# A change to a kernel

A Trainium2 kernel in raw Bass for eight cores. Each change is traced through the code before it is run; then its result is given, and at the end why.

## The inputs

From the reference program:

~~~python
D_MODEL = 2048
BATCH = 4
SEQ = 4096
DEPTH = 2
GRID_W = 64
CTX_LEN = 256
HEAD_DIM = 128
AXIS_DIM = HEAD_DIM // 2
ATT_Q_HEADS = 12
ATT_KV_HEADS = 4
ATT_GROUPS = ATT_Q_HEADS // ATT_KV_HEADS
ATT_WIDTH = ATT_Q_HEADS * HEAD_DIM
KV_WIDTH = ATT_KV_HEADS * HEAD_DIM
AUX_WIDTH = D_MODEL - ATT_WIDTH
AUX_GROUPS = 4
AUX_GROUP_DIM = AUX_WIDTH // AUX_GROUPS
CONV_WIDTH = 3
POOL_WINDOWS = (2, 4, 8, 16)
WINDOW = 128
Q_BLOCK = 128
BAND = Q_BLOCK + 2 * WINDOW
ROPE_THETA = 10000.0
FFN_HIDDEN = -(-8 * D_MODEL // (3 * 256)) * 256
N_MOD = 6
EPS = 1e-6
NEG_INF = -1e30
ATT_SCALE = HEAD_DIM ** -0.5
IN_WIDTHS_AB = (ATT_WIDTH, KV_WIDTH, KV_WIDTH, AUX_WIDTH, AUX_WIDTH, AUX_WIDTH)
IN_WIDTHS_CD = (ATT_WIDTH, KV_WIDTH, KV_WIDTH, AUX_WIDTH)
kernel_name = "hybrid_prefix_dit_block"
def setup_inputs(seed: int = 0) -> dict:
    key = jax.random.key(seed)
    keys = iter(jax.random.split(key, 64))
    f32 = jnp.float32
    def nrm(shape, scale):
        return jax.random.normal(next(keys), shape, f32) * scale
    def gain(n):
        return jnp.ones((n,), f32) + nrm((n,), 0.02)
    d_in_ab = sum(IN_WIDTHS_AB)
    d_in_cd = sum(IN_WIDTHS_CD)
    inp = {}
    inp['x'] = nrm((BATCH, SEQ, D_MODEL), 1.0)
    inp['c'] = nrm((BATCH, D_MODEL), 1.0)
    inp['ctx'] = nrm((BATCH, CTX_LEN, D_MODEL), 1.0)
    inp['c_ctx'] = nrm((D_MODEL,), 1.0)
    inp['l0_norm1_g'] = gain(D_MODEL)
    inp['l0_w_mod'] = nrm((D_MODEL, N_MOD * D_MODEL), 0.5 * D_MODEL ** -0.5)
    inp['l0_b_mod'] = nrm((N_MOD * D_MODEL,), 0.02)
    inp['l0_w_in'] = nrm((D_MODEL, d_in_ab), D_MODEL ** -0.5)
    inp['l0_q_norm_g'] = gain(HEAD_DIM)
    inp['l0_k_norm_g'] = gain(HEAD_DIM)
    inp['l0_conv_w'] = nrm((CONV_WIDTH, AUX_WIDTH), CONV_WIDTH ** -0.5)
    inp['l0_w_out'] = nrm((D_MODEL, D_MODEL), D_MODEL ** -0.5)
    inp['l0_norm2_g'] = gain(D_MODEL)
    inp['l0_w_gate'] = nrm((D_MODEL, FFN_HIDDEN), D_MODEL ** -0.5)
    inp['l0_w_up'] = nrm((D_MODEL, FFN_HIDDEN), D_MODEL ** -0.5)
    inp['l0_w_down'] = nrm((FFN_HIDDEN, D_MODEL), FFN_HIDDEN ** -0.5)
    inp['l1_norm1_g'] = gain(D_MODEL)
    inp['l1_w_mod'] = nrm((D_MODEL, N_MOD * D_MODEL), 0.5 * D_MODEL ** -0.5)
    inp['l1_b_mod'] = nrm((N_MOD * D_MODEL,), 0.02)
    inp['l1_w_in'] = nrm((D_MODEL, d_in_cd), D_MODEL ** -0.5)
    inp['l1_q_norm_g'] = gain(HEAD_DIM)
    inp['l1_k_norm_g'] = gain(HEAD_DIM)
    inp['l1_sink'] = nrm((ATT_Q_HEADS,), 0.5)
    inp['l1_pool_w'] = nrm((AUX_GROUPS, AUX_GROUP_DIM, AUX_GROUP_DIM), AUX_GROUP_DIM ** -0.5)
    inp['l1_pool_scale'] = gain(AUX_WIDTH)
    inp['l1_w_out'] = nrm((D_MODEL, D_MODEL), D_MODEL ** -0.5)
    inp['l1_norm2_g'] = gain(D_MODEL)
    inp['l1_w_gate'] = nrm((D_MODEL, FFN_HIDDEN), D_MODEL ** -0.5)
    inp['l1_w_up'] = nrm((D_MODEL, FFN_HIDDEN), D_MODEL ** -0.5)
    inp['l1_w_down'] = nrm((FFN_HIDDEN, D_MODEL), FFN_HIDDEN ** -0.5)
    inp['final_norm_g'] = gain(D_MODEL)
    return inp
~~~

## The kernel

This version passes the check below. Parts that the changes do not touch are left out, as marked.

~~~python
import numpy as np
from collections import deque
import concourse.bass as bass
import concourse.mybir as mybir
from concourse.bass_utils import run_bass_kernel_spmd
F32 = mybir.dt.float32
BF16 = mybir.dt.bfloat16
AF = mybir.ActivationFunctionType
ALU = mybir.AluOpType
D = 2048
KD = 16
S = 4096
# ... lines 13 to 49 left out
class Slot:
    __slots__ = ("name", "w", "rs", "const", "lo", "hi", "over", "wt", "ws")
    def __init__(self, name):
# ... lines 53 to 56 left out
        self.lo = self.hi = None
# ... lines 58 to 60 left out
class Sched:
# ... lines 62 to 83 left out
    def _deps(self, eng, reads, writes):
        for s in reads:
            for o in s.over:
                assert o.wt <= s.wt, ("stale read", s.name, o.name)
# ... lines 88 to 114 left out
    def _flush(self, reads, writes):
# ... lines 116 to 128 left out
        for _ in range(k):
            _, a = self.held.popleft()
# ... lines 131 to 165 left out
    def emit(self):
# ... lines 167 to 176 left out
        with nc.Block() as block:
            @block.tensor
            def _(e):
                run(qs["pe"], e)
            @block.scalar
            def _(e):
                run(qs["act"], e)
            @block.vector
            def _(e):
                run(qs["dve"], e)
            @block.gpsimd
            def _(e):
                run(qs["pool"], e)
            @block.sync
            def _(e):
# ... lines 192 to 219 left out
def build_program():
# ... lines 221 to 229 left out
    for l in range(2):
        W.append(dict(
# ... lines 232 to 240 left out
        return nc.dram_tensor(name, shape, dt, kind="Internal").ap()
    kT_d = [dscr("kT0", [NKV, 128, NALL], BF16), dscr("kT1", [NKV, 128, NT], BF16)]
    v_d = [dscr("v0", [NKV, 128, NKT, 128], BF16), dscr("v1", [NKV, 128, NT // 128, 128], BF16)]
    q_d = [dscr("q0", [NQH, 128, NT], BF16), dscr("q1", [NQH, 128, 2048], BF16)]
    aux_d = dscr("aux", [4, 128, NT], BF16)
    u_d = dscr("ud", [128, 17, 512], BF16)
    hT_d = dscr("hT", [KD, 128, NT], F32)
    hn_d = dscr("hn", [KD, 128, NT], BF16)
    xn_d = dscr("xn1", [KD, 128, NT], BF16)
    ARENA = 53208
    arena = nc.alloc_sbuf_tensor("arena", [128, ARENA], F32)
    slots = []
    class Region:
        def __init__(self, at):
            self.at = at
        def take(self, name, words, parts=1):
            at = self.at
            self.at += words * parts
            assert self.at <= ARENA, (name, self.at)
            ss = []
            for i in range(parts):
                s = Slot(f"{name}{i}")
                s.lo, s.hi = at + i * words, at + (i + 1) * words
                for o in slots:
                    if o.lo < s.hi and s.lo < o.hi:
                        s.over.append(o)
                        o.over.append(s)
                ss.append(s)
            slots.extend(ss)
            return arena[:, at:at + words * parts], ss
    def bf(ap):
        return ap.bitcast(BF16)
    def v3(ap, a):
        return ap.rearrange("p (a b) -> p a b", a=a)
    R = Region(0)
    cb, (s_cb,) = R.take("cb", NCB // 2)
    cb = bf(cb)
    vecs, (s_vecs,) = R.take("vecs", NV)
    dvc, (s_dvc,) = R.take("dvc", 36)
    dvm, s_dvm = R.take("dvm", 32, 12)
    scvp, (s_scvp,) = R.take("scvp", 256)
    scvp = v3(bf(scvp), 16)
    mst, (s_mst,) = R.take("mst", 512)
    one32, (s_one32,) = R.take("one32", 128)
    NRING = 3
    ringa, s_ring = R.take("ring", 4096, NRING)
    ring = [bf(ringa[:, 4096 * i:4096 * (i + 1)]) for i in range(NRING)]
    s_quad = [[[[Slot(f"quad{i}{w}{a}{b}") for b in range(2)] for a in range(2)] for w in range(2)]
              for i in range(NRING)]
    BASE = R.at
    R = Region(BASE)
    xnA, s_xnA = [], []
    for b in range(5):
        a, (s_,) = R.take(f"xnA{b}", 16 * XPAD[b] // 2)
        xnA.append(v3(bf(a), 16))
        s_xnA.append(s_)
    p1 = R.at
    XG, s_XG = R.take("XG", 1024, 9)
    XG = [XG[:, 1024 * i:1024 * (i + 1)] for i in range(9)]
    p2 = R.at
    R2 = Region(p1)
    csA, s_csA = R2.take("csA", NT, 2)
    p3 = R2.at
    zb, (s_zall,) = R2.take("zb", 2440)
    gcS, s_gcS = R2.take("gcS", 512, 2)
    gcS = [gcS[:, 512 * i:512 * i + 512] for i in range(2)]
    cvt, (s_cvt,) = R2.take("cvt", 512)
    assert R2.at <= p2
    def tset(R, spec, pre=""):
        o = {}
        for nm, k, w, h in spec:
            a, s = R.take(pre + nm, w, k)
            o[nm] = [a[:, w * i:w * (i + 1)] for i in range(k)]
            if h:
                o[nm] = [bf(x) for x in o[nm]]
            o["s_" + nm] = s
        return o
    RA = Region(p2)
    TA = tset(RA, (("ko", 2, 256, 1), ("vb", 2, 256, 1), ("rs", 1, 512, 0), ("ta", 2, 512, 0), ("sqn", 5, 256, 1),
                   ("cs1", 4, 512, 0), ("tr", 1, 512, 0), ("tk", 2, 512, 0), ("t5", 1, 512, 0), ("sqh", 2, 256, 1),
# ... lines 321 to 326 stand in the diff
        return ([bf(x) for x in o] if half else o), s
    assert p1 - BASE == 19488 and p3 - BASE == 24352 and p2 - BASE == 28704
    (kv1,), (s_kv1,) = place(0, "kv1", 4352, 1, True)
    (kv0,), (s_kv0,) = place(19488, "kv0", 4352, 1, True)
    kvb, s_kvb = [kv0, kv1], [s_kv0, s_kv1]
    qa, s_qa = [None, None], [None, None]
    for i, off in ((0, 29216), (1, 4352)):
        a, s_qa[i] = Region(BASE + off).take(f"qa{i}_", 256, 16)
        qa[i] = v3(bf(a), 16)
    hnst, s_hnst = place(8448, "hnst", 1024, 2, True)
    hnst = [v3(x, 4) for x in hnst]
    a, s_Xb = Region(BASE + 10496).take("Xb", 512, 16)
    Xb = v3(a, 16)
    TBs = tset(Region(BASE + 24352), (("tA", 2, 512, 0), ("rs", 1, 512, 0), ("ta", 2, 512, 0), ("sq", 2, 512, 0),
                                         ("acc", 1, 512, 0)))
    pls, s_pls = place(28448, "pls", 256, 2, True)
    Pb, s_P = place(33312, "P", 512, 4, True)
    psw, s_psw = place(35360, "psw", 512, 2, True)
    psv, s_psv = place(36384, "psv", 512, 1, True)
    pso, s_pso = place(36896, "pso", 256, 3, True)
    a, s_Pw = Region(BASE + 33312).take("Pw", 256, 10)
    Pw = [bf(a[:, 1280 * i:1280 * (i + 1)]) for i in range(2)]
    (pwa,), (s_pwa,) = place(35872, "pwa", 512, 1, True)
    (pwf,), (s_pwf,) = place(36384, "pwf", 256, 1, True)
    pws, s_pws = place(36640, "pws", 256, 2, True)
    (kc1, vc1), (s_kc1, s_vc1) = place(0, "kc1", 512, 2, True)
    kc1, vc1 = v3(kc1, 4), v3(vc1, 4)
    kw, vw, s_kw, s_vw = [], [], [], []
    for i, off in enumerate((21024, 1024)):
        (x, y), (sx_, sy_) = place(off, f"kw{i}", 1536, 2, True)
        kw.append(v3(x, 4))
        vw.append(v3(y, 4))
        s_kw.append(sx_)
        s_vw.append(sy_)
    (ub,), (s_ub,) = place(19488, "ub", 6 * 256, 1, True)
    ub = v3(ub, 6)
    class FSet:
        def __init__(self, pre, T, hn, X, aT, S, tmp, hb, sqf):
            self.T, H = T, T // 2
            self.H = H
            def many(nm, w, offs, half=False):
                o, ss = [], []
                for i, off in enumerate(offs):
                    (x,), (y,) = place(off, f"{pre}{nm}{i}_", w, 1, half)
                    o.append(x)
                    ss.append(y)
                return o, ss
            self.hn, self.s_hn = many("hn", T, hn, True)
            self.hn = [v3(x, 2) for x in self.hn]
            self.X, self.s_X = many("X", H, X, True)
            self.X = [v3(x, 2) for x in self.X]
            self.aT, self.s_aT = many("aT", H, aT, True)
            self.S, self.s_S = many("S", 512, S, True)
            self.S = [v3(x, 8) for x in self.S]
            self.N = H if H <= 512 else H // 2
            self.tmp, self.s_tmp = many("t", self.N, tmp)
            self.hb, self.s_hb = many("hb", T, hb)
            self.sqf, self.s_sqf = many("sqf", sqf[0], sqf[1:])
    def run_(at, w, n):
        return [at + w * i for i in range(n)]
    FA = FSet("A", 1280, run_(4480, 1280, 3) + run_(19328, 1280, 3) + run_(0, 1280, 2),
              run_(2560, 640, 3) + [18688, 23168] + run_(33440, 640, 6) + [28448],
              [24448, 27008, 27648] + run_(10880, 640, 12) + [25088, 25728, 26368] + run_(8320, 640, 4),
              run_(29408, 512, 6), [33120, 37280, 23808, 24128, 32480, 32800, 29088],
              run_(29088, 1280, 3), [428, 23872, 32928])
    FB = FSet("B", 1152, run_(4032, 1152, 3) + run_(18688, 1152, 3) + run_(0, 1152, 2),
              run_(2304, 576, 3) + [7488] + run_(22144, 576, 3) + run_(34720, 576, 5),
              run_(8352, 576, 17) + run_(24160, 576, 5),
              run_(29312, 512, 6), [27896, 28448, 28736, 23872, 32384, 8064, 29024],
              run_(28448, 1152, 4), [428, 18144, 27040])
    FC = FSet("C", 1024, run_(4608, 1024, 3) + run_(19200, 1024, 3) + run_(0, 1024, 2),
              run_(2048, 512, 5) + [7680, 18688] + run_(22272, 512, 4) + [33312],
              [26912, 27424, 24352, 24864] + run_(10496, 512, 16) + run_(8448, 512, 2),
              run_(29216, 512, 6), run_(33824, 512, 7),
              run_(29216, 1024, 4), [512, 25376, 25888])
    (accA,), (s_accA,) = place(33440, "accA", 1280)
    (accB,), (s_accB,) = place(33440, "accB", 1152)
    (accC,), (s_accC,) = place(27936, "accC", 1024)
    accl, s_accl = place(25376, "accl", 512, 3)
    (rsB,), (s_rsB,) = place(24096, "rsB", 1152)
# ... lines 407 to 427 left out
    for tb in range(2):
        a, b_ = Region(BASE + 28704 + 2560 * tb).take(f"cs2{tb}_", 1280, 2)
        cs2.append(a)
        s_cs2.append(b_)
    RT = tset(Region(BASE + 33824), (("tr", 2, 512, 0), ("tk", 3, 512, 0), ("t5", 1, 512, 0), ("kn", 3, 256, 1)))
    RT.update(tset(Region(BASE + 2560), (("sqh", 2, 256, 1), ("ko", 4, 256, 1))))
    RT.update(tset(Region(BASE + 23328), (("vb", 3, 256, 1),)))
# ... lines 435 to 443 left out
    class WStream:
# ... lines 445 to 447 left out
        def reset(self):
            self.loaded = self.used = 0
            self.free = list(range(NRING))
            self.slot = {}
        def pump(self):
            while self.loaded < len(self.items) and self.free:
# ... lines 454 to 456 left out
                j, _, n = src.shape
# ... lines 458 to 461 left out
        def take(self, src):
            if sc.plan:
                self.items.append(src)
                return 0
            u = self.used
            self.used += 1
            self.pump()
            assert u < self.loaded, "ring too short for what is held"
            return self.slot.pop(u)
# ... lines 471 to 485 left out
    def mcol(l, j, p, c=0, n=1):
        o = (l * 6 + p) * 32 + j * 16 + c
        return dvm[:, o:o + n]
    def s_mod(l, p):
        return s_dvm[l * 6 + p]
    def mm(e, out, lhsT, rhs, start, stop):
        return e.matmul(out, lhsT=lhsT, rhs=rhs, start=start, stop=stop)
    def mod_gen(l, p, bk=7):
        for t in range(4):
            u = ws.take(W[l]["mod"][4 * p + t])
            wt = w16(u)
            wb = banks[bk]
            def f1(e, wt=wt, wb=wb):
                for kk in range(4):
                    for g in range(4):
                        k = 4 * kk + g
                        ins = mm(e, wb[32 * g:32 * g + 32, :], scvp[:, k, :], wt[:, k, :], kk == 0, kk == 3)
                return ins
            sc.op("pe", f1, reads=[s_ring[u], s_scvp], writes=[s_bank[bk]])
            ws.release(u)
            sc.op("act", lambda e, wb=wb: e.activation(out=mst[:, :], in_=wb[:, :], func=AF.Copy),
                  reads=[s_bank[bk]], writes=[s_mst])
            yield
            def f2(e, wb=wb):
                for cc in range(4):
                    ins = mm(e, wb[:, 2 * cc:2 * cc + 2], mst[:, 128 * cc:128 * cc + 128], vcol(V_SEL, 2), True, True)
                return ins
            sc.op("pe", f2, reads=[s_mst, s_vecs], writes=[s_bank[bk]])
            mv = wb[:, 0:8].rearrange("p (c j) -> p c j", j=2)
            for j in range(2):
                o = mcol(l, j, p, 4 * t, 4)
                sc.op("dve", lambda e, j=j, o=o, mv=mv, t=t: e.tensor_tensor(
                    out=o, in0=mv[:, :, j], in1=vcol(V_BM[l] + 16 * p + 4 * t, 4), op=ALU.add),
                    reads=[s_bank[bk], s_vecs], writes=[s_mod(l, p)])
                if p in (1, 4):
                    gc = (V_G1[l] if p == 1 else V_G2[l]) + 4 * t
                    sc.op("dve", lambda e, o=o: e.tensor_scalar(
                        out=o, in0=o, scalar1=1.0, scalar2=float(np.sqrt(D)), op0=ALU.add, op1=ALU.mult),
                        reads=[s_mod(l, p)], writes=[s_mod(l, p)])
                    sc.op("dve", lambda e, o=o, gc=gc: e.tensor_tensor(
                        out=o, in0=o, in1=vcol(gc, 4), op=ALU.mult),
                        reads=[s_mod(l, p), s_vecs], writes=[s_mod(l, p)])
            yield
    def paced(gen, cost):
        for _ in gen:
            yield cost
    def sq_gen(n, srcs, sq, s_sq, bk, lag):
        m = len(sq)
        assert m > lag
        for c in range(KD + lag):
            if c < KD:
                src, s_src = srcs(c)
                i = c % m
                if c % 2 == 0:
                    sc.op("act", lambda e, i=i, src=src: e.activation(out=sq[i][:, 0:n], in_=src, func=AF.Square),
                          reads=[s_src], writes=[s_sq[i]])
                else:
                    sc.op("dve", lambda e, i=i, src=src: e.tensor_tensor(out=sq[i][:, 0:n], in0=src, in1=src,
                                                                         op=ALU.mult),
                          reads=[s_src], writes=[s_sq[i]])
            d = c - lag
            if d >= 0:
                sc.op("pe", lambda e, d=d: mm(e, banks[bk][:, 0:n], ones, sq[d % m][:, 0:n], d == 0, d == KD - 1),
                      reads=[s_sq[d % m], s_cb], writes=[s_bank[bk]])
            if c < KD or c % 2 == 1:
                yield
    def rstd(n, bk, dst, s_dst):
        sc.op("act", lambda e: e.activation(out=dst, in_=banks[bk][:, 0:n], func=AF.Ln, bias=dcol(DC_CD), scale=1.0),
              reads=[s_bank[bk], s_dvc], writes=[s_dst])
        sc.op("act", lambda e: e.activation(out=dst, in_=dst, func=AF.Exp, scale=-0.5),
              reads=[s_dst], writes=[s_dst])
    def apply1(l, ps_, c, segs, src, s_src, rs, s_rs, ta, s_ta):
        for (lo, hi, j) in segs:
            sc.op("dve", lambda e, lo=lo, hi=hi, j=j: e.scalar_tensor_tensor(
                out=ta[:, lo:hi], in0=src[:, lo:hi], scalar=mcol(l, j, ps_, c), in1=rs[:, lo:hi],
                op0=ALU.mult, op1=ALU.mult), reads=[s_src, s_mod(l, ps_), s_rs], writes=[s_ta])
    def apply2(l, pb_, c, segs, ta, s_ta, dst, s_dst):
        for (lo, hi, j) in segs:
            sc.op("act", lambda e, lo=lo, hi=hi, j=j: e.activation(
                out=dst[:, lo:hi], in_=ta[:, lo:hi], func=AF.Identity, bias=mcol(l, j, pb_, c), scale=1.0),
# ... lines 566 to 586 stand in the diff
        for i in range(max(len(a), len(b))):
            o += a[i:i + 1] + b[i:i + 1]
        return o
    hcount = [0]
    vcount = [0]
    bcount = [0]
    NPB, SBK, RBK = 5, 5, 6
    def next_bank():
        b = bcount[0] % NPB
        bcount[0] += 1
        return b
    def ix(T, nm, i):
        j = i % len(T[nm])
        return T[nm][j], T["s_" + nm][j]
    def head_item(u, cc, T, src, s_src, c0, n, gcol, cs, s_cs, store, first=False, last=False, wsrc=None, post=None):
        h = hcount[0]
        hcount[0] += 1
        pbk = []
        sq, s_sq = ix(T, "sqh", h)
        tr, s_tr = ix(T, "tr", h)
        tk, s_tk = ix(T, "tk", h)
        kn, s_kn = ix(T, "kn", h)
        ko, s_ko = ix(T, "ko", h)
        t5, s_t5 = ix(T, "t5", h)
        def proj():
            pbk.append(next_bank())
            pb = pbk[0]
            if first:
                u[0] = ws.take(wsrc)
            wt = w16(u[0])
            def f(e):
                for k in range(KD):
                    ins = mm(e, banks[pb][:, 0:n], wt[:, k, cc * 128:cc * 128 + 128], src[:, k, c0:c0 + n],
                             k == 0, k == KD - 1)
                return ins
            sc.op("pe", f, reads=[s_ring[u[0]]] + s_src, writes=[s_bank[pb]])
            if last:
                ws.release(u[0])
        def s1():
            pb = pbk[0]
            sc.op("act", lambda e: e.activation(out=sq[:, 0:n], in_=banks[pb][:, 0:n], func=AF.Square),
                  reads=[s_bank[pb]], writes=[s_sq])
# ... lines 629 to 634 stand in the diff
            sc.op("act", lambda e: e.activation(out=tr[:, 0:n], in_=tr[:, 0:n], func=AF.Exp, scale=-0.5),
                  reads=[s_tr], writes=[s_tr])
        def s2b():
            pb = pbk[0]
            sc.op("dve", lambda e: e.scalar_tensor_tensor(
                out=tk[:, 0:n], in0=banks[pb][:, 0:n], scalar=dcol(gcol), in1=tr[:, 0:n], op0=ALU.mult, op1=ALU.mult),
                reads=[s_bank[pb], s_dvc, s_tr], writes=[s_tk])
        def s3():
            sc.op("act", lambda e: e.activation(out=kn[:, 0:n], in_=tk[:, 0:n], func=AF.Copy),
                  reads=[s_tk], writes=[s_kn])
# ... lines 645 to 650 stand in the diff
                  reads=[s_bank[RBK], s_cs[1]], writes=[s_t5])
            sc.op("dve", lambda e: e.tensor_tensor(out=ko[:, 0:n], in0=tk[:, 0:n], in1=t5[:, 0:n], op=ALU.add),
                  reads=[s_tk, s_t5], writes=[s_ko])
            dst, dsl = store
# ... lines 655 to 661 stand in the diff
        bk = []
        vb, s_vb = ix(T, "vb", v)
        def proj():
            bk.append(next_bank())
            if first:
                u[0] = ws.take(wsrc)
            wt = w16(u[0])
            def f(e):
                for k in range(KD):
                    ins = mm(e, banks[bk[0]][:, :], src[:, k, c0:c0 + 128], wt[:, k, :], k == 0, k == KD - 1)
                return ins
            sc.op("pe", f, reads=[s_ring[u[0]]] + s_src, writes=[s_bank[bk[0]]])
            if last:
                ws.release(u[0])
        def s1():
            sc.op("act", lambda e: e.activation(out=vb[:, :], in_=banks[bk[0]][:, :], func=AF.Copy),
                  reads=[s_bank[bk[0]]], writes=[s_vb])
            dst, dsl, heads = store
            sc.late("sp", dst, v3(vb, 4) if heads else vb[:, :], f"{s_vb.name}", [s_vb], [dsl])
            if post:
                post()
        return dict(proj=proj, s1=s1)
    def vstore(l, t):
        return (v_d[l][:, :, t, :].rearrange("h p d -> p h d"), sd(f"v{l}_{t}"), True)
    order0 = [5, 6, 7, 8, 0, 1, 2, 3, 4]
    def segs0(b):
        return [(0, 128, 0), (128, 384, 1), (384, 385, 0)] if b == 4 else [(0, XBLK[b][1], 0)]
    def load_x(i, g):
        b = order0[i]
        n = XPAD[b]
        r = (8 * i + g) % 9
        sc.dma("sp", XG[r][:, 0:2 * n], xB[b][g // 2][:, (g % 2) * 2 * n:(g % 2 + 1) * 2 * n], key=f"XG{r}",
               writes=[s_XG[r]])
    def load_cs1(i):
        if i < 9:
            a, n = XBLK[order0[i]]
            for t in range(2):
                k = 2 * (i % 2) + t
                sc.dma("sp", TA["cs1"][k][:, 0:n], rope[t, :, a:a + n], key=f"cs1{k}", writes=[TA["s_cs1"][k]])
    def norm0_gen(i):
        b = order0[i]
        tgt = i if b > 4 else b
        n = 385 if b == 4 else XBLK[b][1]
        np_ = XPAD[b]
# ... lines 706 to 712 stand in the diff
        if i == 0:
            for c in range(KD):
                src, ss = xc(c)
                apply1(0, 1, c, segs0(b), src, ss, TA["rs"][0], TA["s_rs"][0], src, ss)
            for t in range(4):
                yield
                for c in range(4 * t, 4 * t + 4):
                    apply2(0, 0, c, segs0(b), *xc(c), xnA[tgt][:, c, :], s_xnA[tgt])
                    if c % 2 == 1 and c < 15:
                        load_x(1, c // 2 + 1)
            load_x(2, 0)
            return
        for c in range(KD + 1):
            if c < KD:
                src, ss = xc(c)
                apply1(0, 1, c, segs0(b), src, ss, TA["rs"][0], TA["s_rs"][0], *ix(TA, "ta", c))
            if c > 0:
                apply2(0, 0, c - 1, segs0(b), *ix(TA, "ta", c - 1), xnA[tgt][:, c - 1, :], s_xnA[tgt])
            if i + 1 < 9 and c % 2 == 1 and c < 15:
                load_x(i + 1, c // 2 + 1)
            yield
        if i + 2 < 9:
            load_x(i + 2, 0)
    def load_csA():
        for t in range(2):
            sc.dma("sp", csA[:, NT * t:NT * (t + 1)], rope[t, :, 0:NT], key=f"csA{t}", writes=[s_csA[t]])
    def stage_a0(side):
        for g in range(8):
            load_x(0, g)
        load_x(1, 0)
        n0 = norm0_gen(0)
        for k, _ in enumerate(mod_gen(0, 1, bk=6)):
            for _ in range(2 if k < 7 else 5):
                next(n0)
        next(n0)
        for k, _ in enumerate(mod_gen(0, 0, bk=6)):
            if k % 2 == 1:
                next(n0, None)
            if k == 3:
                load_cs1(0)
        load_cs1(1)
        uk, uv = [0], [0]
        items = []
        for i, b in enumerate(order0):
            a, n = XBLK[b]
            tgt = i if b > 4 else b
            def pre(i=i):
                side.drain()
                if i + 1 < 9:
                    side.add(norm0_gen(i + 1))
                else:
                    load_csA()
            ki, vi = [], []
            cs = TA["cs1"][2 * (i % 2):2 * (i % 2) + 2]
            s_cs = TA["s_cs1"][2 * (i % 2):2 * (i % 2) + 2]
            for h in range(NKV):
                it = head_item(uk, h, TA, xnA[tgt], [s_xnA[tgt]], 0, n, DC_QG + 1,
                               (cs[0][:, 0:n], cs[1][:, 0:n]), s_cs,
                               (kT_d[0][h, :, a:a + n], sd(f"kT0_{h}_{b}")),
                               first=(i == 0 and h == 0), last=(i == 8 and h == 3), wsrc=W[0]["win"][3],
                               post=(lambda i=i: load_cs1(i + 2)) if h == 3 else None)
                if h == 0:
                    it["pre"] = pre
                ki.append(it)
            nt = n // 128
            for t in range(nt):
                vi.append(tok_item(uv, TA, xnA[tgt], [s_xnA[tgt]], t * 128, vstore(0, a // 128 + t),
                                   first=(i == 0 and t == 0), last=(i == 8 and t == nt - 1), wsrc=W[0]["win"][4]))
            items += zip_items(ki, vi) if i else ki + vi
        side.weave(pipe(items), 1.35)
        side.drain()
        items = []
        for t in range(3):
            u = [0]
            for hh in range(4):
                for b in range(5):
                    a, n = QBLK[b]
                    h = 4 * t + hh
                    items.append(head_item(u, hh, TQ, xnA[b], [s_xnA[b]], 0, n, DC_QG,
                                           (csA[:, a:a + n], csA[:, NT + a:NT + a + n]), s_csA,
                                           (q_d[0][h, :, a:a + n], sd(f"q0_{b}")),
                                           first=(hh == 0 and b == 0), last=(hh == 3 and b == 4),
                                           wsrc=W[0]["win"][t]))
        nq = len(items)
        conv_items(items)
        items[nq + 6]["pre"] = lambda: stage_b0(side, 0)
        for _ in pipe(items):
            pass
    def conv_items(items):
        zseg = {4: [(0, 128, 2049), (128, 384, 2179), (384, 385, 2177)]}
        cnt = [0, 0]
        u = [0]
        def aproj(c, which, b, first, last):
            bk = []
            cnt[0] += 1
            n = QBLK[b][1] + (1 if b == 4 and which else 0)
            def f():
                bk.append(next_bank())
                if first:
                    u[0] = ws.take(waux[c])
                    if c == 0:
                        sc.op("dve", lambda e: e.memset(zb[:, :], 0.0), writes=[s_zall])
                wt = w16(u[0], 384)
                o = (1, 2, 0)[which - 1] * 128 if which else 0
                def g(e):
                    for k in range(KD):
                        ins = mm(e, banks[bk[0]][:, 0:n], wt[:, k, o:o + 128], xnA[b][:, k, 0:n], k == 0, k == KD - 1)
                    return ins
                sc.op("pe", g, reads=[s_ring[u[0]], s_xnA[b]], writes=[s_bank[bk[0]]])
                if last:
                    ws.release(u[0])
            return f, bk, n
        def zcols(b):
            return zseg.get(b, [(0, 512, 1 + 512 * b)])
        for c in range(4):
            def gcu(b, c=c):
# ... lines 829 to 833 left out
                items.append(dict(proj=f, s1=A1))
                f2, bk2, n2 = aproj(c, 2, b, False, False)
                def A2():
                    for (lo, hi, zc) in zcols(b):
                        sc.op("dve", lambda e, lo=lo, hi=hi, zc=zc: e.tensor_tensor(
                            out=zb[:, zc:zc + hi - lo], in0=banks[bk2[0]][:, lo:hi], in1=gcS[gi][:, lo:hi], op=ALU.mult),
                            reads=[s_bank[bk2[0]], s_gcS[gi]], writes=[s_zall])
                items.append(dict(proj=f2, s1=A2))
            def gb(b, c=c):
# ... lines 843 to 846 left out
                def A():
                    cw = V_CONV + 3 * c
                    for (lo, hi, zc) in zcols(b)[:2]:
                        m = hi - lo
                        o = cvt[:, lo:hi]
# ... lines 852 to 858 left out
                    ko, sko = ix(TA, "ko", p)
# ... lines 860 to 863 left out
                items.append(dict(proj=f, s1=A))
# ... lines 865 to 869 left out
    def attn_gen(units, gs, S, O, DB):
# ... lines 871 to 908 left out
        for ui, wl in where.items():
            out = []
            m = units[ui]["N"]
            gl = sorted({g for g, _ in wl})
            assert all(len(groups[g]) == 2 and groups[g][0][0] == groups[g][1][0] for g in gl)
# ... lines 914 to 1034 left out
        assert not dq and not later
    def band_gen(units, S, O, DB):
        NU, LA = len(units), len(S) - 1
        def qk(si):
            un = units[si // 5]
            bk = S[si % len(S)]
            def f(e):
                for (k, lo, hi) in un["qk"][si % 5]:
                    ins = mm(e, banks[bk][:, lo:hi], k, un["q"][:, lo:hi], True, True)
# ... lines 1044 to 1073 left out
        def pv(h, j):
# ... lines 1075 to 1078 left out
            def f(e):
                for (v, lo, hi) in un["pv"][k]:
                    ins = e.matmul(banks[ob][:, lo:hi], lhsT=v, rhs=p[:, lo:hi], start=j == 0, stop=j == 4,
# ... lines 1082 to 1099 left out
        for h, un in enumerate(units):
            for at, f in un["hooks"]:
                hooks.setdefault(max(5 * h + at, 0), []).append(f)
# ... lines 1103 to 1128 left out
    def load_qa(l, b, part=None):
        a, n = QBLK[b]
        i = (b + l) % 2
        qrd = [sd(f"q0_{b}")] if l == 0 else [sd(f"q1x_{t}_{si}") for t in range(2) for si, (x, y) in enumerate(SPL0[t])
# ... lines 1133 to 1139 left out
    def hslots(a, n, tag):
        return [sd(f"h{tag}_{t}_{c}") for t in range(2) for c in range(KD)
# ... lines 1142 to 1152 left out
    def hn_store(l, b, d):
        a, n = QBLK[b]
        h = (d // 4) % 2
        sc.late("act", hn_d[d - 3:d + 1, :, a:a + n].rearrange("c p n -> p c n"), hnst[h][:, :, 0:n],
                f"hnst{h}", [s_hnst[h]], [sd(f"hn{l}_{b}")], 6)
# ... lines 1158 to 1172 left out
    def wout_gen(l, b, nblk, F, hook=None, cost=0.7, last=False):
# ... lines 1174 to 1194 left out
        for t in range(4):
            u = ws.take(W[l]["wout"][t])
            wt = w16(u)
            for c in range(4):
                dch = 4 * t + c
                bk = F[dch % len(F)]
                if last and t == 0 and c == 0:
                    for c_ in range(4):
                        def f0(e, wt=wt, c=c_, bk=F[c_]):
                            for k in list(range(8)) + list(range(12, 16)):
# ... lines 1205 to 1239 left out
                for (lo, hi, j) in oseg(b):
                    sc.op("dve", lambda e, dch=dch, lo=lo, hi=hi, j=j, bk=bk: e.scalar_tensor_tensor(
                        out=Xb[:, dch, lo:hi], in0=banks[bk][:, lo:hi], scalar=mcol(l, j, 2, dch),
                        in1=Xb[:, dch, lo:hi], op0=ALU.mult, op1=ALU.add),
                        reads=[s_bank[bk], s_mod(l, 2), s_Xb[dch]], writes=[s_Xb[dch]])
                if c == 3:
                    sc.late("sp", hT_d[4 * t:4 * t + 4, :, a:a + n].rearrange("c p n -> p c n"),
                            Xb[:, 4 * t:4 * t + 4, 0:n], f"hs{t}", s_Xb[4 * t:4 * t + 4], [sd(f"hm{l}_{b}")], 60)
# ... lines 1248 to 1262 left out
    def wout_last(side, l, b, nblk):
        load_hn(l, 0, (6, 7))
        xs = xsum_gen(l, 0)
        for k, _ in enumerate(wout_gen(l, b, nblk, (0, 1, 2, 3), None, 2.0, True)):
            if k >= 20:
                next(xs, None)
        for _ in xs:
            pass
        side.add(norm2_gen(l, b, nblk, 2.0))
    def stage_b0(side, step=1):
        kvl = [(b, g) for b in range(5) for g in range(NKV)]
        def kv_load(k):
# ... lines 1275 to 1278 left out
            sc.dma("sp", kvb[i][:, 0:NALL], kT_d[0][g], key=f"kv{i}k",
                   reads=[sd(f"kT0_{g}_{x}") for x in range(9)], writes=[s_kvb[i]])
# ... lines 1281 to 1290 left out
        for b in range(5):
# ... lines 1292 to 1294 left out
            for g in range(NKV):
# ... lines 1296 to 1301 left out
                if b < 4:
                    for h in range(3 * g, 3 * g + 3):
                        new.append(dict(q=q[:, h, 0:n], qs=[s_qa[b % 2][h]], N=n, tiles=tiles, kvs=kvs,
                                        out=q[:, h, 0:n], outs=[s_qa[b % 2][h]], hook=hook if h == 3 * g else None))
                else:
                    sl = s_qa[b % 2][3 * g:3 * g + 3]
                    new.append(dict(q=q[:, 3 * g:3 * g + 3, 0:128], qs=sl, N=384, a=3, tiles=tiles, kvs=kvs,
                                    out=q[:, 3 * g:3 * g + 3, 0:128], outs=sl, hook=hook))
                    for h in range(3 * g, 3 * g + 3):
                        new.append(dict(q=q[:, h, 128:384], qs=[s_qa[b % 2][h]], N=256, tiles=tiles[17:19],
# ... lines 1312 to 1342 left out
    def load_ub(b):
        if b < 4:
            j0, lo, hi = win(b)
            sc.dma("sp", ub[:, 0:hi - lo + 1, :], u_d[:, lo:hi + 1, :], key="ub",
                   reads=[sd(f"u_{t}") for t in range(lo, hi + 1)], writes=[s_ub])
    def kw_load(b):
        if b < 4:
            i = b % 2
            j0, lo, hi = win(b)
            nb = hi - lo + 1
            sc.dma("sp", kw[i][:, :, 0:128 * nb], kT_d[1][:, :, 128 * lo:128 * (hi + 1)].rearrange("g p n -> p g n"),
                   key=f"kw{i}", reads=[sd("kT1_0")] + ([sd("kT1_1")] if b > 1 else []), writes=[s_kw[i]])
            sc.dma("sp", vw[i][:, :, 0:128 * nb].rearrange("p g (t d) -> p g t d", d=128),
                   v_d[1][:, :, lo:hi + 1, :].rearrange("g p t d -> p g t d"), key=f"vw{i}",
                   reads=[sd(f"v1_{t}") for t in range(lo, hi + 1)], writes=[s_vw[i]])
    def stage_b1(side):
        def pool_gen(b, F=(6, 7)):
            j0, lo, hi = win(b)
            i = (b + 1) % 2
            for g in range(4):
                b0, b1 = F[g % 2], F[(g + 1) % 2]
                def f(e, g=g, b0=b0):
                    for qt in range(4):
                        jt = j0 + qt
                        rels = [r for r in (-1, 0, 1) if lo <= jt + r <= hi]
# ... lines 1368 to 1389 left out
        for b in range(4):
            i = b % 2
            j0, lo, hi = win(b)
            q = qa[1 - i]
            for h in range(NQH):
# ... lines 1395 to 1416 left out
                units.append(dict(q=q[:, h, :], s_q=s_qa[1 - i][h], lo=0 if j0 else 128, qk=parts(kt, kc1),
# ... lines 1418 to 1427 left out
    def ffn_qbs(l, tb):
        c0, T, _ = ffn_dims(l, tb)
        return [b for b in range(5 if l == 0 else 4) if QBLK[b][0] < c0 + T and c0 < QBLK[b][0] + QBLK[b][1]]
    def load_hn(l, tb, gs):
        c0, T, _ = ffn_dims(l, tb)
        fs = FT[l][tb]
        for g in gs:
            sc.dma("sp", fs.hn[g], hn_d[2 * g:2 * g + 2, :, c0:c0 + T].rearrange("c p n -> p c n"),
                   key=f"hn{g}", reads=[sd(f"hn{l}_{b}") for b in ffn_qbs(l, tb)], writes=[fs.s_hn[g]])
# ... lines 1437 to 1454 left out
    def ffn_gen(l, tb, loads, after=None):
# ... lines 1456 to 1469 left out
        def load_res(k):
            if k < 2 * KD:
                si, d = k // KD, k % KD
                a, b = spl[si]
                sc.dma("sp", hres[k], hT_d[d, :, c0 + a:c0 + b], key=f"hres{k % 8}", reads=[sd(f"hp{l}_{tb}_{d}")],
# ... lines 1475 to 1493 left out
        def unit(u, wh, ui, f0, sums):
# ... lines 1495 to 1527 left out
            def extra(at):
                for f in sums.get(at, ()):
# ... lines 1530 to 1566 left out
        def gate_up(half):
            nu = H // N
            us_ = [ws.take(W[l]["wgu"][half * 11])]
            for m in (1, 5, 2, 7):
                ssum(us_[0], 0, m)
            for jj in range(11):
                u = us_[jj]
                for ui in range(nu):
                    first, last = ui == 0, ui == nu - 1
                    plan = [{}, {}]
                    def at(wh, k, *ms):
                        plan[wh].setdefault(k, []).extend(ms)
                    def now(wh, m):
                        return lambda: ssum(u, wh, m)
                    def nxt(m):
                        def f():
                            if len(us_) < jj + 2:
                                us_.append(ws.take(W[l]["wgu"][half * 11 + jj + 1]))
# ... lines 1585 to 1587 left out
                    if first:
                        at(0, 0, now(0, 6))
                        at(0, 1, now(1, 1))
                        at(0, 3, now(1, 5))
                        at(0, 4, now(1, 2))
                        at(1, 0, now(1, 7))
                        at(1, 1, now(1, 6))
                    if more and nu == 2:
                        at(0, 3, nxt(1))
                        at(0, 4, nxt(5))
                        at(1, 1, nxt(2))
                        at(1, 3, nxt(7))
                    elif more:
                        at(1, 2, nxt(1))
                        at(1, 3, nxt(5))
                        at(1, 4, nxt(2), nxt(7))
# ... lines 1604 to 1613 left out
        def load_hb(half, d):
            rd = ([sd(f"hm{l}_{b}") for b in qbs] if half == 0 else [sd(f"hp{l}_{tb}_{d}")])
            sc.dma("sp", hb[d % NHB], hT_d[d, :, c0:c0 + T], key=f"hb{d % NHB}", reads=rd, writes=[s_hb[d % NHB]])
        for half in range(2):
# ... lines 1618 to 1634 left out
            for t in range(8):
                u = ws.take(W[l]["wd"][half * 8 + t])
                wt = ring[u][:, 0:5632].rearrange("p (f n) -> p f n", f=22)
                for c2 in range(2):
# ... lines 1639 to 1667 left out
                    dsl = sd(f"hp{l}_{tb}_{d}") if half == 0 else sd(f"hL{l}_{tb}_{d}")
# ... lines 1669 to 1674 left out
            if half == 1:
                add()
                for _ in xs or ():
# ... lines 1678 to 1697 left out
        for si, (a, b) in enumerate(spl):
# ... lines 1699 to 1705 left out
            for t in range(8):
                u = ws.take(W[l]["wd"][8 + t])
# ... lines 1708 to 1755 left out
    def norm1_gen(tb):
# ... lines 1757 to 1760 left out
        for g in range(KD // w):
            for si, (a, b) in enumerate(SPL0[tb]):
# ... lines 1763 to 1767 left out
                parts.append((lambda x, n=n: v3(x[:, 0:w * n], w),
                              hT_d[w * g:w * g + w, :, c0 + a:c0 + b].rearrange("c p n -> p c n"),
                              [sd(f"hL0_{tb}_{w * g + c}") for c in range(w)], g, a, b, segs))
# ... lines 1771 to 1807 left out
    def load_xn1(g):
        T = TB[0][1]
        sc.dma("sp", xn1[0][g], xn_d[2 * g:2 * g + 2, :, 0:T].rearrange("c p n -> p c n"),
               key=f"xn1{g}", reads=[sd(f"xn1_{g}")], writes=[s_xn1[0][g]])
    def a1_items(side, tb):
# ... lines 1813 to 1844 left out
        for t in range(3):
            u = [0]
            for hh in range(4):
                for si, (a, b) in enumerate(qs):
                    qi.append(head_item(u, hh, RT, sx, s_src, a, b - a, DC_QG + 2,
                                        (cs[:, a:b], cs[:, 1280 + a:1280 + b]), s_cs2[tb],
                                        (q_d[1][4 * t + hh, :, c0 + a:c0 + b], sd(f"q1x_{tb}_{si}")),
# ... lines 1852 to 1859 left out
    def body():
# ... lines 1861 to 1864 left out
        hnl = dict(zip((0, 1, 3, 4, 6, 7, 9, 10), (0, 4, 1, 5, 2, 6, 3, 7)))
# ... lines 1866 to 1925 left out
def _consts(mirror):
# ... lines 1927 to 1936 left out
    L = S
    for g, w in enumerate((2, 4, 8, 16)):
        Bf = np.zeros((384, 384), np.float64)
        for t in range(256):
            pos = (L - 1 - t) if mirror else t
            lo = min(max(pos - w // 2, 0), L)
            hi = min(max(pos - w // 2 + w, 0), L)
            for pp in range(lo, hi):
                tl = (L - 1 - pp) if mirror else pp
                if 0 <= tl < 384:
                    Bf[tl, t] += 1.0 / (hi - lo)
# ... lines 1948 to 1979 left out
def kernel(**inp):
# ... lines 1981 to 2040 left out
    res = run_bass_kernel_spmd(nc, in_maps, core_ids=list(range(8)))
# ... lines 2042 to 2050 left out
~~~

## The check

Each version is built for the chip and then run in the instruction-level simulator with its race detector on. The run must end, and the outputs must be finite and agree with the reference within bounds. A version can fail by a data race, a semaphore race, a deadlock, NaN or inf, wrong values, a read of memory that it has not written, or a refusal by the build. The simulator fills memory that was never written with NaN and refuses most reads of bytes that still belong to an earlier tile.

## Change 1, to the kernel above

~~~diff
--- before.py
+++ after.py
@@ -321,6 +321,13 @@
                    ("kn", 2, 256, 1)))
     TX = tset(Region(p2 + 1024), (("tr", 1, 512, 0), ("tk", 1, 512, 0), ("ko", 2, 256, 1), ("kn", 1, 256, 1)), "x")
     TQ = {k: TA[k] + TX.get(k, []) for k in TA}
+    SQ = [list(TA["sqn"]), list(TA["s_sqn"])]
+    at_ta = p2 + 256 * 4 + 512
+    for i in range(4):
+        a, s = Region(at_ta + 256 * i).take(f"sqx{i}", 256)
+        SQ[0].append(bf(a))
+        SQ[1] += s
+    assert s[0].hi == at_ta + 1024 and TA["s_ta"][0].lo == at_ta and TA["s_ta"][1].hi == at_ta + 1024
     def place(off, name, words, parts=1, half=False):
         a, s = Region(BASE + off).take(name, words, parts)
         o = [a[:, words * i:words * (i + 1)] for i in range(parts)]
@@ -566,21 +573,23 @@
                 reads=[s_ta, s_mod(l, pb_)], writes=[s_dst])
     def pipe(items):
         n = len(items)
-        for t in range(n + 4):
+        for t in range(n + 6):
             def at(k, what):
                 if 0 <= t - k < n:
                     f = items[t - k].get(what)
                     if f:
                         f()
             at(1, "s1")
-            at(2, "s2")
-            at(3, "s3")
-            at(4, "s4")
+            at(3, "s2a")
+            at(6, "s4b")
             yield
             at(0, "pre")
             at(0, "proj")
+            at(4, "s3")
             yield
-            at(2, "s2b")
+            at(2, "s2")
+            at(5, "s4")
+            at(3, "s2b")
             yield
     def zip_items(a, b):
         o = []
@@ -629,6 +638,7 @@
         def s2():
             sc.op("pe", lambda e: mm(e, banks[SBK][:, 0:n], ones, sq[:, 0:n], True, True),
                   reads=[s_sq, s_cb], writes=[s_bank[SBK]])
+        def s2a():
             sc.op("act", lambda e: e.activation(out=tr[:, 0:n], in_=banks[SBK][:, 0:n], func=AF.Ln,
                                                 bias=dcol(DC_CH), scale=1.0),
                   reads=[s_bank[SBK], s_dvc], writes=[s_tr])
@@ -645,6 +655,7 @@
         def s4():
             sc.op("pe", lambda e: mm(e, banks[RBK][:, 0:n], rotm, kn[:, 0:n], True, True),
                   reads=[s_kn, s_cb], writes=[s_bank[RBK]])
+        def s4b():
             sc.op("dve", lambda e: e.tensor_tensor(out=tk[:, 0:n], in0=tk[:, 0:n], in1=cs[0], op=ALU.mult),
                   reads=[s_tk, s_cs[0]], writes=[s_tk])
             sc.op("dve", lambda e: e.tensor_tensor(out=t5[:, 0:n], in0=banks[RBK][:, 0:n], in1=cs[1], op=ALU.mult),
@@ -655,7 +666,7 @@
             sc.late("sp", dst, ko[:, 0:n], f"{s_ko.name}", [s_ko], [dsl])
             if post:
                 post()
-        return dict(proj=proj, s1=s1, s2=s2, s2b=s2b, s3=s3, s4=s4)
+        return dict(proj=proj, s1=s1, s2=s2, s2a=s2a, s2b=s2b, s3=s3, s4=s4, s4b=s4b)
     def tok_item(u, T, src, s_src, c0, store, first=False, last=False, wsrc=None, post=None):
         v = vcount[0]
         vcount[0] += 1
@@ -706,7 +717,7 @@
         def xc(c):
             r = (8 * i + c // 2) % 9
             return XG[r][:, (c % 2) * np_:(c % 2) * np_ + n], s_XG[r]
-        for _ in sq_gen(n, xc, TA["sqn"], TA["s_sqn"], 7, 4):
+        for _ in sq_gen(n, xc, *SQ, 7, 8):
             yield 0.5
         rstd(n, 7, TA["rs"][0][:, 0:n], TA["s_rs"][0])
         yield 0.5
~~~

### Trace

1. The hunks, in the diff's order.
- `SQ`: the five `sqn` buffers plus four new `sqx` slots of 256 words, laid from `at_ta`.
- `pipe`: `n + 6` trips. New places: s1 +1, s2a +3, s4b +6 (phase one); proj 0, s3 +4 (phase two); s2 +2, s4 +5, s2b +3 (phase three).
- `s2` is split into `s2` (matmul to bank 5) and `s2a` (Ln, Exp into `tr`).
- `s4` is split into `s4` (matmul to bank 6) and `s4b` (the three Vector ops, the store and `post`).
- The returned dict gains `s2a` and `s4b`.
- `norm0_gen` calls `sq_gen` with nine buffers and lag 8 in place of five and lag 4.

2. Addresses of `sqx`. `TA` starts at `p2`: `ko` 2x256, `vb` 2x256, `rs` 512, so `ta` begins at p2 + 1536. `at_ta = p2 + 256 * 4 + 512` is also p2 + 1536. Four times 256 words is 1024, which is exactly the two `ta` slots of 512. The last `s` has hi at `at_ta + 1024`, so the new assert holds. Each buffer holds 512 bf16 values and n is at most 512. `take` enters the overlap with `ta` in `over`. Nine buffers against lag 8 meets `assert m > lag`: chunk c writes buffer c % 9 and then the matmul reads (c-8) % 9, so chunk c's matmul is issued in trip c+8 and the buffer is rewritten in trip c+9. The place closes.

3. Can `ta` and `sqx` clobber each other? In one norm every `sqx` read by the matmuls is emitted before `apply1` writes `ta`, and the next norm starts after `side.drain()`. `ta` is written by `apply1` before each read by `apply2`, so the stale-read assert sees a fresh writer. The dependency body is left out, but the order emitted is sound.

4. PSUM banks in `pipe`. Item i takes its bank at trip i and last reads it in s2b at trip i+3, phase three. The bank returns at trip i+5. Bank 5 is written at i+2 phase three and read at i+3 phase one; the next write is i+3 phase three. Bank 6 is written at i+5 phase three and read at i+6 phase one; the next write is i+6 phase three. These close.

5. Rotating SBUF tiles. `sqh` has two: written i+1, read i+2 phase three, rewritten i+3 phase one at the earliest. `tr` has one: written i+3 phase one, read i+3 phase three, rewritten i+4. `kn` has two: written i+4, read i+5, rewritten i+6. These close.

6. `tk` in `TA` has two. It is written by s2b at i+3 phase three, read by s3 at i+4, and read and rewritten by s4b at i+6 phase one. Do two heads sharing a slot come close enough to collide? For blocks with i > 0, `zip_items` puts heads two items apart, so the next user is four items later. For i = 0 the list is `ki + vi`, with heads 0 to 3 at items 0 to 3. Head 2 writes `tk[0]` in trip 5, phase three. Head 0 reads `tk[0]` in s4b in trip 6, phase one. Head 0 therefore combines head 2's normalised key with its own rotation, and its in-place multiply damages head 2 before s3 of head 2 in trip 6, phase two. Heads 1 and 3 do the same. These are finite wrong keys for block 5. `TQ` and `RT` have three `tk`, and there the third item's s2b comes at i+6 phase three, after s4b. Only the first block is hit.

7. `sq_gen` also yields a number of times that depends on lag. It yields `if c < KD or c % 2 == 1`. Old, c to 19: 16, then c = 17 and 19, which is 18. New, c to 23: 16, then 17, 19, 21 and 23, which is 20. Who counts these yields? Most norms are drained by `side`. Block i = 0 is different: `n0 = norm0_gen(0)` is driven by hand in `stage_a0` and is never added to `side`.

8. Hand count of `next(n0)`. `mod_gen` yields twice for each of four t, so k runs 0 to 7. First loop: 7 x 2 + 5 = 19. Then one bare `next(n0)`, making 20. Second loop: once on each odd k, making 24. No printed line advances `n0` later.

9. Old count. Nexts 1 to 18 are the square yields and 19 is the yield after `rstd`. Next 20 emits all `apply1` and stops at the yield of t = 0. Nexts 21 to 24 emit `apply2` for t = 0, 1, 2 and 3, and the last also runs `load_x(2, 0)` and returns. The driver was fitted exactly to 18 yields.

10. New count. Nexts 1 to 20 are the square yields. Next 21 emits `rstd` and yields. Next 22 emits `apply1` and stops at the yield of t = 0. Next 23 emits `apply2` for c = 0..3. Next 24 emits c = 4..7 and stops at the yield of t = 2. The generator is then abandoned. The `apply2` for c = 8..15 is never emitted, nor are `load_x(1, 5)`, `load_x(1, 6)`, `load_x(1, 7)` and `load_x(2, 0)`.

11. Who writes `xnA[0][:, 8:16, :]` before its first read? The first item of block 5 has tgt = 0, and its `proj` reads `src[:, k, c0:c0 + n]` for k = 0..15. The only printed writer before it is `apply2` of `n0`. The next writer of `xnA[0]` is block 0 at i = 4. This is the first stage, and `xnA[0]` begins at BASE, above the constants and ring. The lines before `stage_a0` in `body` are left out, but nothing shown fills this region. The slot is per block, so the wait on `s_xnA[0]` is satisfied by the first eight chunks: no deadlock and no unordered access.

12. Result of that read. The never-written bytes hold the simulator's NaN. The accumulating matmul over k = 8..15 adds NaN to bank 0, and `Square`, Ln and the multiply carry it into `tk`, `ko` and `kT0`. The value tiles of block 5 take the same input. Layer 0 attention reads those keys, so NaN spreads to the outputs.

13. The missing loads: `norm0_gen(1)` reads XG slots (8 + c // 2) % 9 for groups 5, 6 and 7, which are slots 4, 5 and 6, still holding block 5 data. That alone would give finite wrong values, and it comes after the first projection.

14. Ranking. The unwritten half of `xnA[0]` is met first, by the very first key projection, and is certain on every schedule. The `tk` overwrite and the missing `XG` loads come later and are finite. The address, bank and build checks closed. The expected failure is NaN arising from the unfinished `n0`. The same fault could be reported as a read of unwritten memory, but since such memory is filled with NaN, it should show as NaN.

Verdict before the run: it produces NaN or inf (chance of passing: 2 in 100).

### Result

The version read memory that it had not written, or went out of bounds.

~~~text
RuntimeError: Attempt to read data for sbuf tensor arena (id: 6) accessed memory that's uninitialized
~~~

## Trying a fix

Steps 7 to 12 found it: the message's `arena` (id 6) holds `xnA[0]`, whose chunks 8 to 15 `n0`, stopped at `next` 24 of 26, never writes. Two more nexts before `apply1` supply them and the loads. Step 6's `tk` overwrite is cured by zipping block 5 too.

~~~diff
--- before.py
+++ after.py
@@ -754,5 +754,5 @@
         n0 = norm0_gen(0)
         for k, _ in enumerate(mod_gen(0, 1, bk=6)):
-            for _ in range(2 if k < 7 else 5):
+            for _ in range(2 if k < 7 else 7):
                 next(n0)
         next(n0)
@@ -790,5 +790,5 @@
                 vi.append(tok_item(uv, TA, xnA[tgt], [s_xnA[tgt]], t * 128, vstore(0, a // 128 + t),
                                    first=(i == 0 and t == 0), last=(i == 8 and t == nt - 1), wsrc=W[0]["win"][4]))
-            items += zip_items(ki, vi) if i else ki + vi
+            items += zip_items(ki, vi)
         side.weave(pipe(items), 1.35)
         side.drain()
~~~

The first loop now makes 21 nexts: 20 square yields and the one after `rstd`. The bare next emits `apply1`, and four more emit all sixteen `apply2` and the loads. Zipped heads sharing `tk` stand at least three items apart, so `s4b` precedes the next `s2b`. The value weight is taken earlier, but later blocks already hold both weights in the ring of three. Left-out users of `pipe`, especially in layer 1, remain the main risk. Chance of passing: 85 in 100.

The patched version passed the check.

The pass confirms the two extra calls together with the zipping, but tested neither hunk alone, and the patched version was not run on a chip. The extra calls cure the unwritten half of `xnA[0]`. By the code, zipping cures the `tk` overwrite and gives up block 5's keys-first order. The forecast's "at least three items apart" rests on left-out block lengths, so it is likely. No other place to mend shows.

## Why change 1 failed

The calls that advance `n0` must carry it to its end before the first reader of `xnA[0]`. The rule comes from the code: `n0` is driven by hand, and nothing drains what is left of it. Before the change the fixed 24 calls exactly finished it.

A chip would be harmed too: the code never computes half of block 5's normalised input, so the matmul would take whatever SBUF held. Not run.

The trace in hindsight. Steps 7 to 11 decided the case, and recounted they hold.

Step 12, "NaN spreads to the outputs", and step 14, "it should show as NaN", are false: the simulator refused the uninitialized read and the run stopped there.

Step 6's overlap also holds when recounted. Its "four items later" is too general: when a zipped block with only three value tiles (`n // 128` of 3) is followed by another block, the next user of a `tk` slot can be three items later. Block 4 is last in `order0`, so nothing follows it there. Blocks 5 to 8 together seem to cover 4352 - 2432 = 1920 positions, which takes one block of 384 if none is longer than 512 and all are multiples of 128; their lengths are left out. With three items between them, the later `s2b` still follows `s4b`, so the conclusion that only the first block is hit stands. The patched version removes this overlap by zipping block 5 as well. No run showed the overlap as a failure, so its effect on the outputs is not known. The missing `XG` loads of steps 10 and 13 are restored by the two extra calls.

Steps 3 and 11 partly rested on left-out lines, the dependency code and the start of `body`.

To carry over. When a change alters how often a generator yields (here through the lag of `sq_gen`), recount every place that advances it by a fixed number of `next` calls and check that its last writes are still emitted before the first reader.
